# Relocation of the norm-statistics PSUM region and revised semaphore ordering in the ScalarE norm phases and the Pool attention setup

A Trainium2 kernel in raw Bass, reviewed for correctness before it was run.

## The reference

~~~python
import jax, jax.numpy as jnp
from jax import lax
import numpy as np
D_MODEL = 1024
BATCH = 1
SEQ = 1024
DEPTH = 2
N_A = DEPTH // 2
N_B = DEPTH - N_A
RET_HEADS = 4
RET_QK_DIM = D_MODEL // RET_HEADS
RET_V_DIM = 2 * D_MODEL // RET_HEADS
RET_CHUNK = 128
ROPE_BASE = 10000.0
RET_IN_WIDTH = 2 * RET_HEADS * RET_QK_DIM + 2 * RET_HEADS * RET_V_DIM
FOX_HEADS = 16
FOX_HEAD_DIM = D_MODEL // FOX_HEADS
Q_BLOCK = 128
FORGET_BIAS_CENTER = 2.0
D_FF = 4 * D_MODEL
EPS = 1e-6
MAX_POS_OFFSET = 4096
kernel_name = "yoco_retention_forgetting_attention_adaln"
def rms_norm(x, gain):
    xf = x.astype(jnp.float32)
    y = xf * lax.rsqrt(jnp.mean(xf * xf, axis=-1, keepdims=True) + EPS)
    return (y * gain.astype(jnp.float32)).astype(x.dtype)
def ada_modulate(x, gain, shift, scale):
    return rms_norm(x, gain) * (1 + scale[:, None, :]) + shift[:, None, :]
def rotary(x, positions):
    half = x.shape[-1] // 2
    inv_freq = ROPE_BASE ** (-jnp.arange(half, dtype=jnp.float32) / half)
    ang = positions.astype(jnp.float32)[..., None] * inv_freq
    cos = jnp.cos(ang)[:, :, None, :]
    sin = jnp.sin(ang)[:, :, None, :]
    xf = x.astype(jnp.float32)
    x1, x2 = xf[..., :half], xf[..., half:]
    out = jnp.concatenate([x1 * cos - x2 * sin, x1 * sin + x2 * cos], axis=-1)
    return out.astype(x.dtype)
def retention(q, k, v, gammas):
    B, S, H, Dk = q.shape
    Dv = v.shape[-1]
    C = RET_CHUNK
    NC = S // C
    dt = q.dtype
    k = k * (Dk ** -0.5)
    qc = q.reshape(B, NC, C, H, Dk).transpose(1, 0, 3, 2, 4)
    kc = k.reshape(B, NC, C, H, Dk).transpose(1, 0, 3, 2, 4)
    vc = v.reshape(B, NC, C, H, Dv).transpose(1, 0, 3, 2, 4)
    log_g = jnp.log(gammas.astype(jnp.float32))
    idx = jnp.arange(C, dtype=jnp.float32)
    rel = idx[:, None] - idx[None, :]
    intra_decay = jnp.where(rel >= 0, jnp.exp(log_g[:, None, None] * jnp.maximum(rel, 0.0)), 0.0)
    q_decay = jnp.exp(log_g[:, None] * (idx + 1.0))
    k_decay = jnp.exp(log_g[:, None] * (C - 1.0 - idx))
    chunk_decay = jnp.exp(log_g * C)
    scores = jnp.einsum('nbhqd,nbhkd->nbhqk', qc, kc) * intra_decay
    intra = jnp.einsum('nbhqk,nbhkv->nbhqv', scores.astype(dt), vc).astype(jnp.float32)
    def step(state, inp):
        q_i, k_i, v_i = inp
        cross = jnp.einsum('bhqd,bhdv->bhqv', q_i.astype(jnp.float32), state) * q_decay[None, :, :, None]
        upd = jnp.einsum('bhkd,bhkv->bhdv', (k_i.astype(jnp.float32) * k_decay[None, :, :, None]),
                         v_i.astype(jnp.float32))
        return state * chunk_decay[None, :, None, None] + upd, cross
    state0 = jnp.zeros((B, H, Dk, Dv), jnp.float32)
    _, cross = lax.scan(step, state0, (qc, kc, vc))
    out = intra + cross
    return out.transpose(1, 0, 3, 2, 4).reshape(B, S, H, Dv).astype(dt)
def retention_mixer(h, positions, w_in, norm_gain, w_out, gammas):
    B, S, _ = h.shape
    proj = h @ w_in
    qk_w = RET_HEADS * RET_QK_DIM
    v_w = RET_HEADS * RET_V_DIM
    q, k, v, g = jnp.split(proj, [qk_w, 2 * qk_w, 2 * qk_w + v_w], axis=-1)
    q = rotary(q.reshape(B, S, RET_HEADS, RET_QK_DIM), positions)
    k = rotary(k.reshape(B, S, RET_HEADS, RET_QK_DIM), positions)
    v = v.reshape(B, S, RET_HEADS, RET_V_DIM)
    y = retention(q, k, v, gammas)
    y = rms_norm(y, norm_gain).reshape(B, S, v_w)
    return (jax.nn.silu(g) * y) @ w_out
def shared_kv(x, c_act, kv_norm_gain, kv_w_ada, kv_b_ada, kv_w, forget_bias, k_norm_gain):
    B, S, D = x.shape
    shift, scale = jnp.split(c_act @ kv_w_ada + kv_b_ada, 2, axis=-1)
    h = ada_modulate(x, kv_norm_gain, shift, scale)
    kvf = h @ kv_w
    k, v, f = jnp.split(kvf, [D, 2 * D], axis=-1)
    k = rms_norm(k.reshape(B, S, FOX_HEADS, FOX_HEAD_DIM), k_norm_gain)
    v = v.reshape(B, S, FOX_HEADS, FOX_HEAD_DIM)
    log_f = jax.nn.log_sigmoid(f.astype(jnp.float32) + forget_bias.astype(jnp.float32))
    f_cum = jnp.cumsum(log_f, axis=1)
    return k, v, f_cum
def forgetting_attention(q, k, v, f_cum):
    B, S, H, Dh = q.shape
    NB = S // Q_BLOCK
    scale = Dh ** -0.5
    k_pos = jnp.arange(S)
    fk = f_cum.transpose(0, 2, 1)
    qb = q.reshape(B, NB, Q_BLOCK, H, Dh).transpose(1, 0, 3, 2, 4)
    fq = fk.reshape(B, H, NB, Q_BLOCK).transpose(2, 0, 1, 3)
    def block(args):
        q_blk, fq_blk, blk = args
        logits = jnp.einsum('bhqd,bkhd->bhqk', q_blk, k).astype(jnp.float32) * scale
        logits = logits + fq_blk[..., None] - fk[:, :, None, :]
        q_pos = blk * Q_BLOCK + jnp.arange(Q_BLOCK)
        causal = k_pos[None, :] <= q_pos[:, None]
        logits = jnp.where(causal, logits, -jnp.inf)
        p = jax.nn.softmax(logits, axis=-1).astype(v.dtype)
        return jnp.einsum('bhqk,bkhd->bqhd', p, v)
    out = lax.map(block, (qb, fq, jnp.arange(NB)))
    return out.transpose(1, 0, 2, 3, 4).reshape(B, S, H, Dh)
def fox_mixer(h, k, v, f_cum, w_in, q_norm_gain, w_out):
    B, S, D = h.shape
    q, og = jnp.split(h @ w_in, 2, axis=-1)
    q = rms_norm(q.reshape(B, S, FOX_HEADS, FOX_HEAD_DIM), q_norm_gain)
    y = forgetting_attention(q, k, v, f_cum).reshape(B, S, D)
    return (jax.nn.sigmoid(og) * y) @ w_out
def sq_relu_mlp(h, w1, w2):
    return jnp.square(jax.nn.relu(h @ w1)) @ w2
def setup_inputs(seed: int = 0) -> dict:
    key = jax.random.key(seed)
    ks = jax.random.split(key, 24)
    f32 = jnp.float32
    D = D_MODEL
    def w(k, shape, fan_in, s=1.0):
        return jax.random.normal(k, shape, f32) * (s * fan_in ** -0.5)
    def gain(k, shape):
        return 1.0 + 0.02 * jax.random.normal(k, shape, f32)
    x = jax.random.normal(ks[0], (BATCH, SEQ, D), f32)
    c = jax.random.normal(ks[1], (BATCH, D), f32)
    offset = jax.random.randint(ks[2], (BATCH, 1), 0, MAX_POS_OFFSET, dtype=jnp.int32)
    positions = offset + jnp.arange(SEQ, dtype=jnp.int32)[None, :]
    return {
        "x": x,
        "c": c,
        "positions": positions,
        "norm_mix_gain": gain(ks[3], (DEPTH, D)),
        "norm_mlp_gain": gain(ks[4], (DEPTH, D)),
        "w_ada": w(ks[5], (DEPTH, D, 6 * D), D, 0.5),
        "b_ada": 0.02 * jax.random.normal(ks[6], (DEPTH, 6 * D), f32),
        "w_mlp_in": w(ks[7], (DEPTH, D, D_FF), D),
        "w_mlp_out": w(ks[8], (DEPTH, D_FF, D), D_FF),
        "ret_w_in": w(ks[9], (N_A, D, RET_IN_WIDTH), D),
        "ret_norm_gain": gain(ks[10], (N_A, RET_HEADS, RET_V_DIM)),
        "ret_w_out": w(ks[11], (N_A, RET_HEADS * RET_V_DIM, D), RET_HEADS * RET_V_DIM),
        "kv_norm_gain": gain(ks[12], (D,)),
        "kv_w_ada": w(ks[13], (D, 2 * D), D, 0.5),
        "kv_b_ada": 0.02 * jax.random.normal(ks[14], (2 * D,), f32),
        "kv_w": w(ks[15], (D, 2 * D + FOX_HEADS), D),
        "forget_bias": FORGET_BIAS_CENTER + 0.1 * jax.random.normal(ks[16], (FOX_HEADS,), f32),
        "k_norm_gain": gain(ks[17], (FOX_HEAD_DIM,)),
        "fox_w_in": w(ks[18], (N_B, D, 2 * D), D),
        "q_norm_gain": gain(ks[19], (N_B, FOX_HEAD_DIM)),
        "fox_w_out": w(ks[20], (N_B, D, D), D),
    }
def reference(x, c, positions, norm_mix_gain, norm_mlp_gain, w_ada, b_ada, w_mlp_in, w_mlp_out,
              ret_w_in, ret_norm_gain, ret_w_out, kv_norm_gain, kv_w_ada, kv_b_ada, kv_w,
              forget_bias, k_norm_gain, fox_w_in, q_norm_gain, fox_w_out):
    c_act = jax.nn.silu(c)
    gammas = 1.0 - jnp.power(2.0, -5.0 - jnp.arange(RET_HEADS, dtype=jnp.float32))
    k_sh = v_sh = f_sh = None
    for layer in range(DEPTH):
        if layer == N_A:
            k_sh, v_sh, f_sh = shared_kv(x, c_act, kv_norm_gain, kv_w_ada, kv_b_ada, kv_w,
                                         forget_bias, k_norm_gain)
        ada = c_act @ w_ada[layer] + b_ada[layer]
        sh1, sc1, g1, sh2, sc2, g2 = jnp.split(ada, 6, axis=-1)
        h = ada_modulate(x, norm_mix_gain[layer], sh1, sc1)
        if layer < N_A:
            mix = retention_mixer(h, positions, ret_w_in[layer], ret_norm_gain[layer],
                                  ret_w_out[layer], gammas)
        else:
            j = layer - N_A
            mix = fox_mixer(h, k_sh, v_sh, f_sh, fox_w_in[j], q_norm_gain[j], fox_w_out[j])
        x = x + g1[:, None, :] * mix
        h = ada_modulate(x, norm_mlp_gain[layer], sh2, sc2)
        x = x + g2[:, None, :] * sq_relu_mlp(h, w_mlp_in[layer], w_mlp_out[layer])
    return x
_drawn_inputs = setup_inputs
def setup_inputs(seed=0):
    import zlib
    import numpy as np
    out = dict(_drawn_inputs(seed))
    spreads = {}
    factors = {'norm_mix_gain': 7.494,
     'norm_mlp_gain': 4.746,
     'ret_norm_gain': 8.0,
     'kv_norm_gain': 31.413,
     'kv_b_ada': 8.0,
     'forget_bias': 8.0,
     'k_norm_gain': 32.922,
     'q_norm_gain': 32.906}
    for name, (base, spread) in spreads.items():
        noise = np.random.default_rng([zlib.crc32(name.encode()), seed]).standard_normal(out[name].shape)
        drawn = base * np.exp(spread * noise) if base else spread * noise
        out[name] = __import__('jax').numpy.asarray(drawn.astype(out[name].dtype))
    for name, factor in factors.items():
        out[name] = (out[name] * factor).astype(out[name].dtype)
    return out
~~~

## The kernel before

This version failed with a data race:

~~~text
PsumBankConflict: PSUM bank conflict (core 0): PE WRITE(ps) and the earlier DVE READ(ps) both use PSUM bank 4, partitions 0-31, and nothing orders them: the earlier instruction is DVE instruction #464 and engine PE is only synchronized with DVE instructions through #463. Two engines may not access one 2048-byte PSUM bank within the same 32-partition quadrant at the same time, reads included and whether or not their bytes overlap (here partitions 0-127 on DVE and 0-127 on PE): the bank is one single-ported RAM per partition and the hardware does not arbitrate. On trn2 the NEFF runs to completion and NRT reports TRAINIUM_NC_ERROR_TYPE_PSUM_COLLISION (NRT_EXEC_COMPLETED_WITH_ERR, code 1004), a colliding read can return corrupted data and a colliding Activation or DVE write is mostly dropped; measured for every pairing of a PE write, an Activation read or write and a DVE read or write in one block, clean across quadrants and across banks. Order the two with a semaphore wait, or put them on different banks. (neuron-cc's scheduler fences such pairs, in a pass concourse does not run; Tile serializes the accesses to each PSUM bank.)
[cut]
~~~

Parts that the change does not touch are left out, as marked.

~~~python
from contextlib import ExitStack
import numpy as np
import concourse.bass as bass
from concourse import mybir
ALU = mybir.AluOpType
ACT = mybir.ActivationFunctionType
AX = mybir.AxisListType
F32 = mybir.dt.float32
F32R = mybir.dt.float32r
BF16 = mybir.dt.bfloat16
I32 = mybir.dt.int32
P = 128
D = 1024
S = 1024
KT = D // P
HALF = 512
D_FF = 4 * D
RET_HEADS = 4
RET_DK = D // RET_HEADS
RET_DV = 2 * D // RET_HEADS
VT = RET_DV // P
FOX_HEADS = 16
FOX_DH = D // FOX_HEADS
EPS = 1e-6
MASK = -1e30
W_QK, W_V, W_G = 0, 8, 16
W_RET = 24
W_MLP0 = 32
W_FK, W_FV = 64, 68
W_FQ, W_OG = 72, 76
W_FOX = 80
# ... lines 32 to 36 left out
E_QK, E_V, E_G, E_FK, E_FV, E_FQ, E_OG = 16, 80, 80, 144, 176, 176, 208
T_V, T_FK, T_FV, T_FQ = 16, 144, 144, 208
# ... lines 39 to 55 left out
def build(nc, x, vec_a, vec_b, forget_bias, positions, w_ada, kv_w_ada, w_mlp_in, w_mlp_out, ret_w_in,
          ret_w_out, kv_w, fox_w_in, fox_w_out, ret_decay, out):
    with ExitStack() as ctx:
        def sem(name):
            return ctx.enter_context(nc.semaphore(name))
        def sb(name, shape, dt=F32):
            return ctx.enter_context(nc.sbuf_tensor(name, shape, dt))
        def region(nbytes, *layouts):
            base, sets = nc.sbuf_base, []
            for layout in layouts:
                with ExitStack() as scope:
                    sets.append([scope.enter_context(nc.sbuf_tensor(n, s, d)) for n, s, d in layout])
                    assert nc.sbuf_base - base <= nbytes + 64, (layout[0][0], nc.sbuf_base - base)
            sb(f"region_of_{layouts[0][0][0]}", [P, nbytes // 4])
            return sets
        xT = sb("xT", [P, KT, S])
        (h_hi, h_lo), (rq, rk, rv, rg, rdec, rs), (fq, fk, fv, fog, pt1), (out_stage,) = region(
            64 * 1024,
            [("h_hi", [P, KT, S], F32R), ("h_lo", [P, KT, S], F32R)],
            [("rq", [P, 2, S], F32), ("rk", [P, 2, S], F32), ("rv", [P, 8, RET_DV], F32),
             ("rg", [P, VT, S], F32), ("rdec", [P, S], F32), ("rs", [P, 2, HALF], F32)],
            [("fq", [P, 2, 2, S], F32), ("fk", [P, 2, 2, S], F32), ("fv", [P, 2, 8, 192], F32),
             ("fog", [P, S], F32), ("pt1", [P, 8, HALF], F32)],
            [("out_stage", [P, 8, S], F32)])
        (z_hi, z_lo), (stage, cosT, sinT), (_, wf_hi, wf_lo) = region(
            32 * 1024,
            [("z_hi", [P, 4, S], F32R), ("z_lo", [P, 4, S], F32R)],
            [("stage", [P, 6, S], F32), ("cosT", [P, S], F32), ("sinT", [P, S], F32)],
            [("under_stage", [P, 6, S], F32), ("wf_hi", [P, KT, P], F32R), ("wf_lo", [P, KT, P], F32R)])
        w_raw = sb("w_raw", [P, 2, 2048])
        w_hi = sb("w_hi", [P, 2, 2048], F32R)
        w_lo = sb("w_lo", [P, 2, 2048], F32R)
        misc = sb("misc", [P, 5, S])
        rstd = sb("rstd", [P, S])
        ident = sb("ident", [P, P])
        mean_all = sb("mean_all", [P, P])
        mean_head = sb("mean_head", [P, P])
        one_col = sb("one_col", [P, 2])
        ident_b = sb("ident_b", [P, P], BF16)
        mask_b = sb("mask_b", [P, P], BF16)
        rows_a = sb("rows_a", [112, P])
        rows_b = sb("rows_b", [67, P])
        ada = sb("ada", [P, 112])
        bias_a = sb("bias_a", [P, 112])
        vec = sb("vec", [P, 67])
        c_act = sb("c_act", [P, KT])
        mod = sb("mod", [P, 5, KT])
        gain_now = sb("gain_now", [P, VT])
        neg_max = sb("neg_max", [P, 4])
        f_bias = sb("f_bias", [FOX_HEADS, 1])
        wf_raw = sb("wf_raw", [P, KT, FOX_HEADS])
        relu_out = misc[:, 2:4, :]
        sq_out = misc[:, 0:2, :]
        ada_raw = misc[:, 0:2, :]
        ada_acc = misc[:, 2, :]
        y_ret = misc[:, 0:2, :].rearrange("p a (b n) -> p (a b) n", n=HALF)
        y_sq = misc[:, 2, :].rearrange("p (b n) -> p b n", n=HALF)
        z_ret = misc[:, 3, :].rearrange("p (b n) -> p b n", n=HALF)
        rstd_ret = misc[:, 4, 0:HALF]
        probs = misc[:, 0:2, :]
        pt0 = misc[:, 2:4, :].rearrange("p a (b n) -> p (a b) n", n=HALF)
        y_fox = misc[:, 4, :]
        inv_sum = rstd[:, 0:HALF]
        MIX0_G, MLP_G, KV_G, RET_G, C_AT, KG, QG, FREQ = 0, 16, 32, 40, 56, 64, 65, 66
        ps = ctx.enter_context(nc.psum_tensor("ps", [P, 4, 2, HALF], F32))
        pair = [ps[:, b, :, :].rearrange("p a n -> p (a n)") for b in range(4)]
        bank = [ps[:, b // 2, b % 2, :] for b in range(8)]
        ada_ps = bank[6]
        stat_ps = pair[2]
        def scratch(name, shape):
            return nc.dram_tensor(name, shape, F32, kind="Internal").ap()
        qk_s = scratch("qk_s", (16, P, S))
        g_s = scratch("g_s", (16, P, S))
        v_s = scratch("v_s", (S, 2 * D))
        fk_s = scratch("fk_s", (8, P, S))
        fq_s = scratch("fq_s", (8, P, S))
        og_s = scratch("og_s", (8, P, S))
        fv_s = scratch("fv_s", (S, D))
        fc_s = scratch("fc_s", (2, FOX_HEADS, S))
        const_step, const_ready = sem("const_step"), sem("const_ready")
        small_loaded, pos_loaded, wf_loaded = sem("small_loaded"), sem("pos_loaded"), sem("wf_loaded")
        stage_dma = [sem(f"stage_dma{i}") for i in range(8)]
        w_loaded = [sem(f"w_loaded{i}") for i in range(2)]
        ada_loaded = [sem(f"ada_loaded{i}") for i in range(2)]
        hi_done, lo_done = sem("hi_done"), sem("lo_done")
        w_begun = sem("w_begun")
        a_full, a_free = sem("a_full"), sem("a_free")
        d_full, d_free = sem("d_full"), sem("d_free")
        sq_ready, sq_used, stat_full = sem("sq_ready"), sem("sq_used"), sem("stat_full")
        var_ready, rstd_done = sem("var_ready"), sem("rstd_done")
        xn_ready, h_hi_done, h_lo_done = sem("xn_ready"), sem("h_hi_done"), sem("h_lo_done")
        dve_step, act_step = sem("dve_step"), sem("act_step")
        vec_ps, vec_sb, c_done, mod_done = sem("vec_ps"), sem("vec_sb"), sem("c_done"), sem("mod_done")
        ada_acc_done, ada_ps_done, ada_read = sem("ada_acc_done"), sem("ada_ps_done"), sem("ada_read")
        angle_ready, trig_done = sem("angle_ready"), sem("trig_done")
        rot_done = sem("rot_done")
        t_full, t_copied = sem("t_full"), sem("t_copied")
        hsq_ready, hsum_full = sem("hsq_ready"), sem("hsum_full")
        hvar_read = sem("hvar_read")
        hvar_ready, hrstd_done = sem("hvar_ready"), sem("hrstd_done")
        hn_done = sem("hn_done")
        z_ready, z_hi_done, z_lo_done = sem("z_ready"), sem("z_hi_done"), sem("z_lo_done")
        ret_loaded, ret_g_loaded, att_done = sem("ret_loaded"), sem("ret_g_loaded"), sem("att_done")
        score_full, score_done = sem("score_full"), sem("score_done")
        y_full, y_copied, y_squared, y_used = sem("y_full"), sem("y_copied"), sem("y_squared"), sem("y_used")
        ysq_used, yvar_full, yvar_ready, yrstd_done = (
            sem("ysq_used"), sem("yvar_full"), sem("yvar_ready"), sem("yrstd_done"))
        wf_hi_done, wf_lo_done, wf_zero = sem("wf_hi_done"), sem("wf_lo_done"), sem("wf_zero")
        f_z, f_abs, f_ln, f_cum, f_saved = sem("f_z"), sem("f_abs"), sem("f_ln"), sem("f_cum"), sem("f_saved")
        aug_ones = sem("aug_ones")
        fox_loaded = [sem(f"fox_loaded{i}") for i in range(2)]
        og_loaded, og_used = sem("og_loaded"), sem("og_used")
        logit_full, max_done, exp_done = sem("logit_full"), sem("max_done"), sem("exp_done")
        pt_full, pt_copied = sem("pt_full"), sem("pt_copied")
        pv_full, pv_read = sem("pv_full"), sem("pv_read")
        inv_done = sem("inv_done")
        out_done = sem("out_done")
        blocks = [(hf, b, max(P * b, HALF * hf), HALF * (hf + 1) - max(P * b, HALF * hf))
                  for hf in range(2) for b in range(4 * hf + 4)]
        NB = len(blocks)
        def in_w(w):
            return w.rearrange("(k p) n -> p k n", p=P)
        def in_part(t, slot, u, k):
            return t[:, slot, k * 256 + u * P:k * 256 + (u + 1) * P]
        def out_part(t, slot, m, k):
# ... lines 181 to 184 left out
        T_SLOT = 4
# ... lines 186 to 250 left out
        def _(pool):
# ... lines 252 to 260 left out
            for t in range(8):
                pool.dma_start(xin[t], x[t * P:(t + 1) * P, :]).then_inc(stage_dma[t], 16)
            pool.dma_start(misc[:, 3, :].bitcast(I32), positions.partition_broadcast(P))\
                .then_inc(pos_loaded, 16)
# ... lines 265 to 267 left out
            def spill(slot, dst, waited, value):
                wait_run(waited, value)
                pool.dma_start(dst, stage[:, slot, :]).then_inc(stage_dma[slot], 16)
            def v_tiles(dst, unit):
                return dst.rearrange("(b p) n -> p b n", p=P)[:, :, bass.ds(unit * P, P)]
            def spill_v(slot, dst, value):
                wait_run(t_copied, value)
                pool.dma_start(dst, stage[:, slot, :].rearrange("p (b n) -> p b n", n=P))\
                    .then_inc(stage_dma[slot], 16)
            with pool.Fori(0, 4) as i:
                for j in range(4):
                    spill(j, qk_s[bass.ds(i * 4 + j, 1)].rearrange("a p n -> p (a n)"),
                          rot_done, i * 2 + (j // 2 + 1))
            with pool.Fori(0, 4) as i:
                for j in range(4):
                    spill_v(T_SLOT + j % 2, v_tiles(v_s, i * 4 + j), i * 4 + (j + 1))
            with pool.Fori(0, 4) as i:
                for j in range(4):
                    spill(j, g_s[bass.ds(i * 4 + j, 1)].rearrange("a p n -> p (a n)"),
                          a_free, i * 4 + (A_G + j + 1))
            for j in range(4):
                pool.wait_ge(stage_dma[j], E_FK)
            for j in range(2):
                pool.wait_ge(stage_dma[T_SLOT + j], T_FK)
            def load_head(h):
                def tiles(src, first, n):
                    return src[bass.ds(first, n)].rearrange("a p n -> p a n")
                pool.dma_start(rq[:], tiles(qk_s, h * 2, 2)).then_inc(ret_loaded, 16)
                pool.dma_start(rk[:], tiles(qk_s, h * 2 + 8, 2)).then_inc(ret_loaded, 16)
                pool.dma_start(rdec[:], ret_decay[bass.ds(h, 1)].rearrange("a p n -> p (a n)"))\
                    .then_inc(ret_loaded, 16)
                pool.dma_start(rv[:], v_s.rearrange("(b p) n -> p b n", p=P)[:, :, bass.ds(h * RET_DV, RET_DV)])\
                    .then_inc(ret_loaded, 16)
            def load_gate(h):
                pool.dma_start(rg[:], g_s[bass.ds(h * VT, VT)].rearrange("a p n -> p a n"))\
                    .then_inc(ret_g_loaded, 16)
            load_head(0)
            load_gate(0)
            with pool.Fori(1, RET_HEADS) as h:
                wait_run(att_done, h)
                load_head(h)
                wait_run(y_used, h * 8)
                load_gate(h)
            with pool.Fori(0, 2) as i:
                for j in range(4):
                    spill(j, fk_s[bass.ds(i * 4 + j, 1)].rearrange("a p n -> p (a n)"),
                          hn_done, i * 4 + (j + 3))
            with pool.Fori(0, 2) as i:
                for j in range(4):
                    spill_v(T_SLOT + j % 2, v_tiles(fv_s, i * 4 + j), i * 4 + (16 + j + 1))
            pool.wait_ge(f_cum, 2)
            pool.dma_start(fc_s[0], misc[0:FOX_HEADS, 0, :]).then_inc(f_saved, 16)
            pool.dma_start(fc_s[1], misc[0:FOX_HEADS, 1, :]).then_inc(f_saved, 16)
            with pool.Fori(0, 2) as i:
                for j in range(4):
                    spill(j, fq_s[bass.ds(i * 4 + j, 1)].rearrange("a p n -> p (a n)"),
                          hn_done, i * 4 + (8 + j + 3))
            with pool.Fori(0, 2) as i:
                for j in range(4):
                    spill(j, og_s[bass.ds(i * 4 + j, 1)].rearrange("a p n -> p (a n)"),
                          a_free, i * 4 + (A_OG + j + 1))
            for j in range(4):
                pool.wait_ge(stage_dma[j], E_OG + 32)
            for j in range(2):
                pool.wait_ge(stage_dma[T_SLOT + j], T_FQ)
            pool.wait_ge(f_saved, 32)
            nc.gpsimd.memset(fq[64:66, :, :, :], 1.0).then_inc(aug_ones, 1)
            nc.gpsimd.memset(fk[64:66, :, :, :], 1.0).then_inc(aug_ones, 1)
            nc.gpsimd.memset(fv[:, :, :, 64:128], 1.0).then_inc(aug_ones, 1)
            pool.wait_ge(aug_ones, 3)
            def load_fox(pr, par):
                for hd in range(2):
                    def head_rows(src):
                        return src[bass.ds(pr, 1), 64 * hd:64 * hd + 64, :].rearrange("a p n -> p (a n)")
                    done = fox_loaded[par]
                    pool.dma_start(fq[0:64, par, hd, :], head_rows(fq_s)).then_inc(done, 16)
                    pool.dma_start(fk[0:64, par, hd, :], head_rows(fk_s)).then_inc(done, 16)
                    pool.dma_start(fq[64:65, par, hd, :], fc_s[0, bass.ds(pr * 2 + hd, 1), :]).then_inc(done, 16)
                    pool.dma_start(fk[65:66, par, hd, :], fc_s[1, bass.ds(pr * 2 + hd, 1), :]).then_inc(done, 16)
                    pool.dma_start(fv[:, par, :, 128 * hd:128 * hd + 64],
                                   fv_s.rearrange("(b p) n -> p b n", p=P)[:, :, bass.ds(pr * P + 64 * hd, 64)])\
                        .then_inc(done, 16)
            def load_og(pr):
                pool.dma_start(fog[:], og_s[bass.ds(pr, 1)].rearrange("a p n -> p (a n)")).then_inc(og_loaded, 16)
            load_fox(0, 0)
            load_og(0)
            load_fox(1, 1)
            with pool.Fori(0, 3) as i:
                for par in range(2):
                    wait_run(og_used, i * 2 + (par + 1))
                    load_og(i * 2 + (par + 1))
                    wait_run(pv_full, i * 8 + (par * 4 + 4))
                    load_fox(i * 2 + (par + 2), par)
            pool.wait_ge(og_used, 7)
            load_og(7)
        @block.scalar
        def _(act):
            step = Tally(act_step)
            def prep(p, slot, first=False):
                act.wait_ge(w_loaded[slot], (p // 2) * 16 + 16 if isinstance(p, int) else p * 8 + (16 - 8 * slot))
                if not first:
                    act.wait_ge(w_begun, p)
                nc.scalar.activation(w_hi[:, slot, :], w_raw[:, slot, :], ACT.Copy).then_inc(hi_done, 1)
            def squares(a, ready):
                for k in range(KT):
                    act.wait_ge(*ready(k))
                    if k >= 2:
                        act.wait_ge(sq_used, 8 * a + k - 1)
                    nc.scalar.activation(squared(a)[:, k % 2, :], xT[:, k, :], ACT.Square)\
                      .then_inc(sq_ready, 1)
            def root(a):
                act.wait_ge(var_ready, a + 1)
                nc.scalar.activation(rstd[:], rstd[:], ACT.Sqrt).then_inc(rstd_done, 1)
            def h_high(b, shift):
                act.wait_ge(mod_done, b + 1)
                for k in range(KT):
                    act.wait_ge(xn_ready, 8 * b + k + 1)
                    nc.scalar.activation(h_hi[:, k, :], stage[:, k % 2, :], ACT.Identity,
                                         scale=mod[:, b, k:k + 1], bias=ada[:, shift + k:shift + k + 1])\
                      .then_inc(h_hi_done, 1)
            def evac(job, j, slot_free, func=ACT.Copy):
                act.wait_ge(a_full, job + (j + 1))
                act.wait_ge(stage_dma[j], slot_free)
                nc.scalar.activation(stage[:, j, :], a_pair(job, j), func).then_inc(a_free, 1)
            def a_pair(job, j):
                base = job if isinstance(job, int) else job_parity
                return pair[(base + j) % 2]
            act.wait_ge(vec_sb, 2)
            nc.scalar.activation(c_act[:], vec[:, C_AT:C_AT + KT], ACT.Silu).then_inc(c_done, 1)
            for f in range(KT):
                act.wait_ge(a_full, f + 1)
                nc.scalar.activation(xT[:, f, :], pair[f % 2], ACT.Copy).then_inc(a_free, 1)
            squares(0, lambda k: (a_free, k + 1))
            prep(0, 0, first=True)
            act.wait_ge(angle_ready, 2)
            nc.scalar.activation(sinT[:], sinT[:], ACT.Sin).then_inc(trig_done, 1)
            nc.scalar.activation(cosT[:], cosT[:], ACT.Sin, scale=-1.0, bias=float(np.pi / 2)).then_inc(trig_done, 1)
            root(0)
            h_high(0, ADA0)
            def in_phase(trips, w_base, a_base, slot_base, per_body, func=ACT.Copy, first=False):
                nonlocal job_parity
                job_parity = a_base
                with act.Fori(0, trips) as i:
                    for j in range(4):
                        if j % 2 == 0:
                            prep(i * 2 + (w_base + j // 2 + 1), (j // 2 + 1) % 2,
                                 first=False)
                        evac(i * 4 + a_base, j, i * per_body + slot_base, func)
            job_parity = 0
            in_phase(4, W_QK, A_QK, E_QK, 16)
            in_phase(4, W_V, A_V, E_V, 0)
            in_phase(4, W_G, A_G, E_G, 16, ACT.Silu)
            with act.Fori(0, RET_HEADS) as h:
                def y_out(hf):
                    act.wait_ge(y_full, h * 2 + (hf + 1))
                    if hf == 1:
                        act.wait_ge(y_used, h * 8 + 4)
                    for v in range(VT):
                        nc.scalar.activation(y_ret[:, v, :], bank[v], ACT.Copy).then_inc(y_copied, 1)
                    for v in range(VT):
                        if v >= 2:
                            act.wait_ge(ysq_used, h * 4 + (2 * hf + v - 1))
                        act.wait_ge(y_copied, h * 8 + (4 * hf + v + 1))
                        nc.scalar.activation(y_sq[:, v % 2, :], y_ret[:, v, :], ACT.Square).then_inc(y_squared, 1)
# ... lines 432 to 441 left out
            def mlp(trips_from, trips, w_base, a_base, z_base, last=False):
                def slice_(s, fin=False):
                    for j in range(4):
                        if j % 2 == 0:
                            prep(s * 4 + (w_base + j // 2 + 1), (j // 2 + 1) % 2)
                        act.wait_ge(a_full, s * 4 + (a_base + j + 1))
                        act.wait_ge(z_ready, s * 4 + (z_base + j - 1))
                        nc.scalar.activation(relu_out[:, j % 2, :], pair[(a_base + j) % 2], ACT.Relu)\
                          .then_inc(a_free, 1)
                        act.wait_ge(a_free, s * 4 + (a_base + j + 1))
                        nc.scalar.activation(z_hi[:, j, :], relu_out[:, j % 2, :], ACT.Square)\
                          .then_inc(z_hi_done, 1)
                    prep(s * 4 + (w_base + 3), 1)
                    if not fin:
                        prep(s * 4 + (w_base + 4), 0)
                with act.Fori(0, trips) as s:
                    slice_(s)
                if last:
                    slice_(trips, fin=True)
            squares(1, lambda k: (d_free, D_MLP0 - 8 + k + 2))
            root(1)
            h_high(1, ADA0 + 24)
            mlp(0, 8, W_MLP0, A_MLP0, Z_MLP0)
            def head_norm_phase(trips, w_base, a_base, slot_base, u_base):
                def sqrt_of(u, j):
                    act.wait_ge(hvar_ready, u + (j + 1))
                    nc.scalar.activation(stage[:, T_SLOT + j % 2, :], stage[:, T_SLOT + j % 2, :], ACT.Sqrt)\
                      .then_inc(hrstd_done, 1)
                with act.Fori(0, trips) as i:
                    for j in range(4):
                        if j % 2 == 0:
                            prep(i * 2 + (w_base + j // 2 + 1), (j // 2 + 1) % 2)
                        act.wait_ge(a_full, i * 4 + (a_base + j + 1))
                        act.wait_ge(stage_dma[j], i * 16 + slot_base)
                        nc.scalar.activation(stage[:, j, :], pair[(a_base + j) % 2], ACT.Copy).then_inc(a_free, 1)
                        act.wait_ge(a_free, i * 4 + (a_base + j + 1))
                        act.wait_ge(hn_done, i * 4 + (u_base + j + 1))
                        nc.scalar.activation(stage[:, T_SLOT + j % 2, :], stage[:, j, :], ACT.Square)\
                          .then_inc(hsq_ready, 1)
                        if j:
                            sqrt_of(i * 4 + u_base, j - 1)
                    sqrt_of(i * 4 + u_base, 3)
            squares(2, lambda k: (d_free, D_FOX - 8 + k + 2))
            root(2)
            h_high(2, ADAKV)
            head_norm_phase(2, W_FK, A_FK, E_FK, 0)
            in_phase(2, W_FV, A_FV, E_FV, 0)
            act.wait_ge(wf_zero, 2)
            act.wait_ge(wf_loaded, 16)
            nc.scalar.activation(wf_hi[:, :, 0:FOX_HEADS], wf_raw[:], ACT.Copy).then_inc(wf_hi_done, 1)
            act.wait_ge(a_full, A_FF + 1)
            nc.scalar.activation(misc[0:FOX_HEADS, 0, :], pair[A_FF % 2][0:FOX_HEADS, :], ACT.Identity,
                                 bias=f_bias[:, 0:1]).then_inc(a_free, 1)
            act.wait_ge(f_abs, 1)
            nc.scalar.activation(misc[0:FOX_HEADS, 1, :], misc[0:FOX_HEADS, 1, :], ACT.Exp, scale=-1.0)
            step.add(nc.scalar.activation(misc[0:1, 4, 0:1], one_col[0:1, 0:1], ACT.Copy))
            act.wait_ge(act_step, step.now())
            nc.scalar.activation(misc[0:FOX_HEADS, 1, :], misc[0:FOX_HEADS, 1, :], ACT.Ln, bias=1.0)\
              .then_inc(f_ln, 1)
            act.wait_ge(a_full, A_FQ)
            h_high(3, ADA1)
            head_norm_phase(2, W_FQ, A_FQ, E_FQ, 8)
            in_phase(2, W_OG, A_OG, E_OG, 16, ACT.Sigmoid)
            def pt_copy(pr16, st):
                i = st % 8
                dst = (pt0 if i < 4 else pt1)[:, 0:i + 1, (i % 4) * P:(i % 4 + 1) * P]
                act.wait_ge(pt_full, pr16 + (st + 1))
                nc.scalar.activation(dst, pair[2].rearrange("p (b n) -> p b n", n=P)[:, 0:i + 1, :], ACT.Copy)\
                  .then_inc(pt_copied, 1)
            with act.Fori(0, 2) as g:
                with act.Fori(0, 2) as pp:
                    for par in range(2):
                        pr16 = g * 64 + pp * 32 + par * 16
                        for st in range(16):
                            w = P * (st % 8 + 1)
                            act.wait_ge(max_done, pr16 + (st + 1))
                            nc.scalar.activation(probs[:, st % 2, 0:w], pair[st % 2][:, 0:w], ACT.Exp,
                                                 bias=neg_max[:, st % 4:st % 4 + 1]).then_inc(exp_done, 1)
                            if st:
                                pt_copy(pr16, st - 1)
                        pt_copy(pr16, 15)
                        act.wait_ge(z_ready, g * 4 + pp * 2 + (Z_FOX + par + 1))
                        nc.scalar.activation(z_hi[:, bass.ds(pp * 2 + par, 1), :].rearrange("p a n -> p (a n)"),
                                             y_fox, ACT.Copy).then_inc(z_hi_done, 1)
                prep(g * 2 + (W_FOX + 1), 1)
                prep(g * 2 + (W_FOX + 2), 0)
            squares(3, lambda k: (d_free, D_MLP1 - 8 + k + 2))
            root(3)
            h_high(4, ADA1 + 24)
            mlp(0, 7, W_MLP1, A_MLP1, Z_MLP1, last=True)
            for t in range(8):
                act.wait_ge(a_full, A_OUT + t + 1)
                nc.scalar.activation(out_stage[:, t, :], pair[(A_OUT + t) % 2], ACT.Copy).then_inc(a_free, 1)
        @block.vector
        def _(dve):
            step = Tally(dve_step)
            TT, TS, STT = nc.vector.tensor_tensor, nc.vector.tensor_scalar, nc.vector.scalar_tensor_tensor
            def chain(ins):
                step.add(ins)
                dve.wait_ge(dve_step, step.now())
            def prep(p, slot):
                dve.wait_ge(hi_done, p + 1)
                TT(w_lo[:, slot, :], w_raw[:, slot, :], w_hi[:, slot, :].bitcast(F32), ALU.subtract)\
                    .then_inc(lo_done, 1)
            def ada_tile(chunk, k):
                dve.wait_ge(ada_loaded[k % 2], chunk * 64 + (16 * (k // 2) + 16))
                if k == 0:
                    ins = TS(ada_acc, ada_raw[:, 0, :], c_act[:, 0:1], None, ALU.mult)
                else:
                    dve.wait_ge(ada_acc_done, chunk * 8 + k)
                    ins = STT(out=ada_acc, in0=ada_raw[:, k % 2, :], scalar=c_act[:, k:k + 1], in1=ada_acc,
                              op0=ALU.mult, op1=ALU.add)
                ins.then_inc(ada_acc_done, 1)
            def ada_columns(chunk):
                dve.wait_ge(ada_ps_done, chunk + 1)
                cols = bass.ds(chunk * 8, 8)
                TT(ada[:, cols], ada_ps[:, 0:8], bias_a[:, cols], ALU.add).then_inc(ada_read, 1)
            def modulation(b, scale_at, gain_at):
# ... lines 560 to 562 left out
            def variance(a):
                dve.wait_ge(stat_full, a + 1)
                chain(TS(rstd[:], stat_ps, EPS, None, ALU.add))
                nc.vector.reciprocal(rstd[:], rstd[:]).then_inc(var_ready, 1)
            def normed(b, shift):
# ... lines 568 to 599 left out
            TWO_PI = 2 * np.pi
# ... lines 601 to 603 left out
            MAGIC, PI = 1.5 * 2 ** 23, 3.1415925
# ... lines 605 to 629 left out
            def rotary(unit, j):
                dve.wait_ge(a_free, unit + (A_QK + j + 2))
                x1, x2 = stage[:, j, :], stage[:, j + 1, :]
                t1, t2 = stage[:, T_SLOT, :], stage[:, T_SLOT + 1, :]
                step.add(TT(t1, x1, sinT[:], ALU.mult))
                chain(TT(t2, x2, sinT[:], ALU.mult))
# ... lines 636 to 649 left out
            def v_copy(n, j, slot_free):
                dve.wait_ge(t_full, n + (j + 1))
                dve.wait_ge(stage_dma[T_SLOT + j % 2], slot_free)
                nc.vector.tensor_copy(stage[:, T_SLOT + j % 2, :], pair[2]).then_inc(t_copied, 1)
            dve.wait_ge(rot_done, 8)
            with dve.Fori(0, 4) as i:
# ... lines 656 to 669 left out
            def add_job(job, m, gate):
                dve.wait_ge(d_full, job + (m + 1))
                STT(out=xT[:, m, :], in0=pair[2 + m % 2], scalar=ada[:, gate + m:gate + m + 1],
                    in1=xT[:, m, :], op0=ALU.mult, op1=ALU.add).then_inc(d_free, 1)
            dve.wait_ge(ada_read, 14)
# ... lines 675 to 758 left out
            def head_norms(trips, w_base, a_base, u_base, gain_at):
                def var(u, j):
                    t = stage[:, T_SLOT + j % 2, :]
                    dve.wait_ge(hsum_full, u + (j + 1))
                    TS(t, pair[2], EPS, None, ALU.add).then_inc(hvar_read, 1)
                    dve.wait_ge(hvar_read, u + (j + 2))
                    nc.vector.reciprocal(t, t).then_inc(hvar_ready, 1)
                def apply(u, j):
                    dve.wait_ge(hrstd_done, u + (j + 1))
                    STT(out=stage[:, j, :], in0=stage[:, j, :], scalar=vec[:, gain_at:gain_at + 1],
                        in1=stage[:, T_SLOT + j % 2, :], op0=ALU.mult, op1=ALU.mult).then_inc(hn_done, 1)
                with dve.Fori(0, trips) as i:
                    for j in range(4):
# ... lines 772 to 802 left out
            for j in range(4):
                dve.wait_ge(stage_dma[j], E_FV)
            norm(None, 3, ADA1 + 8, MIX0_G + 8, ADA1)
            chain(TS(vec[:, QG:QG + 1], vec[:, QG:QG + 1], float(FOX_DH) ** -0.5, None, ALU.mult))
            for j in range(2):
                dve.wait_ge(stage_dma[T_SLOT + j], T_FQ)
            head_norms(2, W_FQ, A_FQ, 8, QG)
            with dve.Fori(0, 2) as i:
                for j in (0, 2):
                    prep(i * 2 + (W_OG + j // 2 + 1), (j // 2 + 1) % 2)
            with dve.Fori(0, 2) as g:
                with dve.Fori(0, 2) as pp:
                    for par in range(2):
# ... lines 816 to 828 left out
                        for st in range(16):
                            w = P * (st % 8 + 1)
                            dve.wait_ge(logit_full, pr16 + (st + 1))
                            nc.vector.tensor_reduce(neg_max[:, st % 4:st % 4 + 1], pair[st % 2][:, 0:w],
                                                    AX.X, ALU.max, negate=True).then_inc(max_done, 1)
                            if st in (6, 10, 14):
# ... lines 835 to 855 left out
        def _(pe):
            MM = nc.tensor.matmul
# ... lines 858 to 890 left out
            def norm_sums(a):
                for k in range(KT):
                    pe.wait_ge(sq_ready, 8 * a + k + 1)
                    for hf in range(2):
                        m = MM(stat_ps[:, hf * HALF:(hf + 1) * HALF], mean_all[:],
                               squared(a)[:, k % 2, hf * HALF:(hf + 1) * HALF], start=k == 0, stop=k == KT - 1)
                    if k < KT - 1:
                        m.then_inc(sq_used, 1)
                m.then_inc(stat_full, 1)
            def ada_sums(chunk, first=False):
# ... lines 901 to 911 left out
            for f in range(KT):
                if f >= 2:
                    pe.wait_ge(a_free, f - 1)
                for t in range(8):
                    if f == 0:
                        pe.wait_ge(stage_dma[t], 16)
                    m = nc.tensor.transpose(pair[f % 2][:, t * P:(t + 1) * P], xin[t][:, f * P:(f + 1) * P], ident[:])
                m.then_inc(a_full, 1)
            pe.wait_ge(vec_sb, 2)
# ... lines 921 to 923 left out
            def v_transposes(a_job, n, j):
                pe.wait_ge(a_free, a_job + (j + 1))
                pe.wait_ge(t_copied, n + j) if not isinstance(n, int) or n + j > 0 else None
                for b in range(8):
                    m = nc.tensor.transpose(pair[2][:, b * P:(b + 1) * P], stage[:, j, b * P:(b + 1) * P], ident[:])
                m.then_inc(t_full, 1)
            def in_body(i, w_base, a_base, h_ready, after=None):
# ... lines 931 to 1016 left out
            def head_sums(u, j):
                pe.wait_ge(hsq_ready, u + (j + 1))
                pe.wait_ge(hvar_read, u + (j + 1))
                for hf in range(2):
                    cols = slice(hf * HALF, (hf + 1) * HALF)
                    m = MM(pair[2][:, cols], mean_head[:], stage[:, T_SLOT + j % 2, cols], start=True, stop=True)
                m.then_inc(hsum_full, 1)
            norm_sums(2)
# ... lines 1025 to 1039 left out
            with pe.Fori(0, 2) as g:
                with pe.Fori(0, 2) as pp:
                    for par in range(2):
                        pr16 = g * 64 + pp * 32 + par * 16
                        pr4 = g * 16 + pp * 8 + par * 4
                        pe.wait_ge(aug_ones, 3)
                        pe.wait_ge(d_free, g * 8 + (D_FOX + 1))
                        pe.wait_ge(fox_loaded[par], g * 320 + pp * 160 + 160)
                        def logits(st):
# ... lines 1049 to 1055 left out
                            c0 = HALF * (i // 4)
                            MM(pair[st % 2][:, c0:w], q, fk[0:66, par, hd, c0:w], start=True, stop=False)
                            MM(pair[st % 2][:, w - P:w], ident_b[:], mask_b[:], start=False, stop=True)\
                                .then_inc(logit_full, 1)
                        def transposes(st):
# ... lines 1061 to 1063 left out
                            for b in range(st % 8 + 1):
                                m = nc.tensor.transpose(pair[2][:, b * P:(b + 1) * P],
                                                        probs[:, st % 2, b * P:(b + 1) * P], ident[:])
                            m.then_inc(pt_full, 1)
# ... lines 1068 to 1092 left out
            for t in range(8):
                pe.wait_ge(a_free, A_OUT + t - 1)
                for f in range(KT):
                    if t == 0:
                        pe.wait_ge(d_free, D_END - 8 + f + 2)
                    m = nc.tensor.transpose(pair[(A_OUT + t) % 2][:, f * P:(f + 1) * P], xT[:, f, t * P:(t + 1) * P],
                                            ident[:])
                m.then_inc(a_full, 1)
def kernel(x, c, positions, norm_mix_gain, norm_mlp_gain, w_ada, b_ada, w_mlp_in, w_mlp_out, ret_w_in,
# ... lines 1102 to 1127 left out
    args = [nc.dram_tensor(k, v.shape, mybir.dt.from_np(v.dtype), kind="ExternalInput").ap()
            for k, v in arrays.items()]
    res = nc.dram_tensor("out", (S, D), F32, kind="ExternalOutput").ap()
# ... lines 1131 to 1134 left out
~~~

## The change

The norm statistics move from the PSUM pair shared with the output-projection jobs to `pair[0]`, so that a norm can start while VectorE is still adding the last projection tiles into `xT`. The `sq_used` wait is rebased to the seven increments that each norm really makes. ScalarE now waits for the `fv` spills before it reuses the two T slots for the query head norm. The three Pool memsets of the augmented rows are put in a strict order.

~~~diff
--- before.py
+++ after.py
@@ -120,9 +120,9 @@
         ps = ctx.enter_context(nc.psum_tensor("ps", [P, 4, 2, HALF], F32))
         pair = [ps[:, b, :, :].rearrange("p a n -> p (a n)") for b in range(4)]
         bank = [ps[:, b // 2, b % 2, :] for b in range(8)]
         ada_ps = bank[6]
-        stat_ps = pair[2]
+        stat_ps = pair[0]
         def scratch(name, shape):
             return nc.dram_tensor(name, shape, F32, kind="Internal").ap()
         qk_s = scratch("qk_s", (16, P, S))
         g_s = scratch("g_s", (16, P, S))
@@ -331,9 +331,11 @@
             for j in range(2):
                 pool.wait_ge(stage_dma[T_SLOT + j], T_FQ)
             pool.wait_ge(f_saved, 32)
             nc.gpsimd.memset(fq[64:66, :, :, :], 1.0).then_inc(aug_ones, 1)
+            pool.wait_ge(aug_ones, 1)
             nc.gpsimd.memset(fk[64:66, :, :, :], 1.0).then_inc(aug_ones, 1)
+            pool.wait_ge(aug_ones, 2)
             nc.gpsimd.memset(fv[:, :, :, 64:128], 1.0).then_inc(aug_ones, 1)
             pool.wait_ge(aug_ones, 3)
             def load_fox(pr, par):
                 for hd in range(2):
@@ -371,9 +373,9 @@
             def squares(a, ready):
                 for k in range(KT):
                     act.wait_ge(*ready(k))
                     if k >= 2:
-                        act.wait_ge(sq_used, 8 * a + k - 1)
+                        act.wait_ge(sq_used, 7 * a + k - 1)
                     nc.scalar.activation(squared(a)[:, k % 2, :], xT[:, k, :], ACT.Square)\
                       .then_inc(sq_ready, 1)
             def root(a):
                 act.wait_ge(var_ready, a + 1)
@@ -499,8 +501,10 @@
             nc.scalar.activation(misc[0:FOX_HEADS, 1, :], misc[0:FOX_HEADS, 1, :], ACT.Ln, bias=1.0)\
               .then_inc(f_ln, 1)
             act.wait_ge(a_full, A_FQ)
             h_high(3, ADA1)
+            for j in range(2):
+                act.wait_ge(stage_dma[T_SLOT + j], T_FQ)
             head_norm_phase(2, W_FQ, A_FQ, E_FQ, 8)
             in_phase(2, W_OG, A_OG, E_OG, 16, ACT.Sigmoid)
             def pt_copy(pr16, st):
                 i = st % 8
~~~

## The check

The check is the build for the chip, then a run in the instruction-level simulator with its race detector on. The run must end, and the outputs must be finite and agree with the reference within bounds. The ways it can end:

A. it passes
B. a data race: two accesses to the same memory (SBUF, PSUM or DRAM) that nothing orders, a PSUM bank conflict among them
C. a semaphore race: a wait that different increments can meet, or an increment or clear that is not ordered with a wait and can change what the wait sees
D. deadlock or hang: instructions wait on each other for ever, whether the build finds the cycle, the simulator stops, or the run times out
E. NaN or inf turns up in an output or on the way
F. wrong values: finite, but they differ from the reference by more than the check allows
G. a read of memory that was never written or still holds another tile's data, or an access out of bounds
H. the build refuses the kernel: no space, an operand or instruction that the hardware rules do not allow, or a check of the builder such as low-precision accumulation
I. the chip stops the program with an error

## The review, before the run

**Reported conflict.** Before the change, `norm_sums(1)` wrote bank 4, while `add_job` reads `pair[2 + m % 2]`. PE issues job m=7 once add m=5 is done, and the first square waits only for an early `d_free`. Add m=6 was therefore unordered. This fits DVE #464 against #463. With `stat_ps = pair[0]` (banks 0 and 1), the statistics no longer share a bank with the D jobs.

**New neighbours of `pair[0]`.** The bank × quadrant rule in the Trainium skill's PSUM page must now hold against the A jobs, `y_out` and the logits.
- Norm 0: ScalarE finishes all eight `xT` copies before `squares(0)` in its own order. PE waits `sq_ready` before it writes.
- Norm 1: the `y_out` reads of `bank[v]` precede `squares(1)` on ScalarE.
- Norm 2: the Relu reads precede `squares(2)` in the same way.
- Norm 3: the last even logits tile is st=14. VectorE reduces it, then ScalarE waits `max_done` and runs Exp. `squares(3)` comes later, so `sq_ready` carries both reads to PE.
- Next writer after a norm: an A job needs h. The chain is the `stat_ps` read, `var_ready`, `rstd_done`, `xn_ready`, `h_hi_done`, `h_lo_done`, then PE. It is closed.

**`pair[2]` without the statistics.**
- The first FK `head_sums` follows matmuls that need h, which VectorE prepares after its adds.
- The first FV transpose waits `a_free`. ScalarE got there past `hvar_ready` for unit 7, which follows that unit's `pair[2]` read.
- In attention, `d_free >= g * 8 + (D_FOX + 1)` covers all eight adds of the previous group if the base is 1. The other `d_free` waits use the same base.

**`sq_used`.** Only k<7 increments, so there are seven per norm. Square k needs use k-2, and the count then is 7a+(k-2)+1 = 7a+k-1, as written. The old form at a=2, k=7 asked for 22 when at most 21 exist, so ScalarE would have stuck. At a=3, k=7 the new value is 27 of 28, and PE reaches it after square 5. Slots 0 and 1 of the next norm are covered by the earlier `stat_full`, `var_ready` chain.

**T slots.** `stage_dma[4]` and `stage_dma[5]` receive 16 + 8·16 = 144 by the end of V, then 4·16 more for FV, giving 208 = `T_FQ`. Pool issues those spills before it waits for `f_cum`, so the new ScalarE wait closes no cycle. Without it, ScalarE could square into a slot still being read by DMA, because its `hn_done` target was already met by FK.

**Stage slots.** The counts 16, 80, 144, 176, 208 and 240 match the spills per phase.

**Pool.** The memset targets overlay `h_hi` and `h_lo`. The waits on `E_OG + 32` follow the OG evacuations, hence PE's last h reads. The three memsets reach 1, 2 and 3 in order, and the row DMAs start after 3. This also respects the GPSIMD page's warning that consecutive Pool instructions are not a barrier. Each `load_fox` makes ten increments of 16, matching PE's 160 per use. Reloads wait for `pv_full`.

**Head norm.** The waits imply two prior `hn_done` increments and one prior `hvar_read`. With those bases, every reuse of a T slot waits for the apply two units back.

**Attention.** Exp st follows `pt_copy(st-2)`, so a `probs` slot is free before it is rewritten. The `neg_max` ring of four is safe. The diagonal stays unmasked, so the maximum is finite and the row sum is at least about one.

**Build.** No shape or operand changes, and the earlier version built and ran as far as norm 1.

**Least trust.** The path from MLP0 to the output had not run in the version shown. The VectorE order of `prep` against `add_job` in the MLP, the PV reads and the forget-gate scratch are not visible. The q and k gains near 33 push logits to about 1000, so small projection errors matter, though the hi/lo split and fp32 logits should contain them.

Chances: A 0.60, B 0.14, C 0.04, D 0.07, E 0.02, F 0.10, G 0.01, H 0.01, I 0.01.

Forecast: A

## The result

The version passed the check.

## Why

**Bank conflict.** The earlier run decides the fault it names: PE wrote PSUM bank 4 while a DVE read of that bank was unordered. Bank 4 is the first half of `pair[2]`, the old `stat_ps`. `add_job` reads `in0=pair[2 + m % 2]`, so even tiles sit there. A norm may start early because `squares` waits on an early `d_free`, such as `D_MLP0 - 8 + k + 2`. The sums therefore shared a bank with a later add. This reading fits the message, which does not say which norm it was.

With `stat_ps = pair[0]` the sums use banks 0 and 1, and the adds stay in banks 4 to 7. Earlier readers of `pair[0]` now have to be finished:
- The `xT` copies, the `y_out` copies and the Relu reads precede the squares in ScalarE's code. `pe.wait_ge(sq_ready, 8 * a + k + 1)` carries them to PE.
- In attention the max read reaches ScalarE by `max_done`, and Exp follows it before `squares(3)`.
- The read of `stat_ps` by VectorE reaches the next matmul job through `var_ready`, `rstd_done`, `xn_ready`, `h_hi_done` and `h_lo_done`.

A slip to `pair[3]` would have put the sums on the banks of odd adds, including m=7, with the same early gate (not run).

**`sq_used`.** `if k < KT - 1` with KT = 8 gives seven increments per norm. Square k needs the use of square k-2, which brings the count to 7a + k - 1, exactly the new wait.

The old `8 * a + k - 1` was only tighter at a=1: it asked for 9 at k=2, and 7 + 2 = 9 can be reached. At a=2, k=2 it asked for 17. Two norms give 14, and squares 0 and 1 allow two more, so 16 is the most. ScalarE would wait for PE, and PE for `sq_ready` of square 2, which ScalarE had not issued. That is a deadlock by count (not run).

**T slots.** `stage_dma[4]` and `stage_dma[5]` reach 16 + 8 × 16 = 144 after V and 144 + 4 × 16 = 208 after FV, which is `T_FQ`. The query head norm opens with `hn_done` targets of 9 and 10. Pool's own FK waits, `i * 4 + (j + 3)`, end at 10, so FK already meets both.

Without the new ScalarE wait, none of the printed waits holds the first two squares behind the FV spills that read those slots (not run). VectorE had such a wait, but only on its own stream. Pool issues the FV spills before it waits for `f_cum`, so the new wait closes no visible cycle.

**Pool.** The memsets write disjoint places, and `pool.wait_ge(aug_ones, 3)` already stood before the loads. The new waits for 1 and 2 can be met in order. Whether they were needed is not shown.

**Numbers.** The pass shows that the output is finite and within bounds with head gains near 33. It gives no margin.

**Not settled.** No run leaves out one part of the change. The printed message of the earlier run names one conflict and no other fault, so the need for the other three parts rests on reading. The MLP order on VectorE, the PV reads and the job gates on PE are in lines left out. There the pass is the only evidence.

## On a chip

The pass does not show how the real activation tables behave: the Trainium skill's page "ScalarE: Activation LUTs" measures `exp` up to 165 ULP and `sqrt` up to 58 ULP off for inputs in [1,2), and nothing shown says how closely the simulator models that or how wide the error margin is. A run of this version on a chip is not shown.

## The review in hindsight

The review forecast the result. The deciding step was to treat `pair[0]` as a newly shared region and to check each norm's earlier readers and its next writer, instead of stopping once the reported bank was vacated. Recounting `stage_dma` up to `T_FQ` and checking that the new wait closes no cycle was the second.

Two points are looser than they could be, and neither changed the letter. On the old wait it wrote "at a=2, k=7 asked for 22 when at most 21 exist". The totals and the conclusion are right, but the stall comes earlier. At k=2 the wait asks for 17 while only squares 0 and 1 have been issued, so at most 16 can exist. Comparing with the norm's total can miss what can have happened by that point in the stream.

It also said that the Pool waits respect "the GPSIMD page's warning". That warning concerns an instruction which reads partitions that another core wrote. These memsets read nothing and write disjoint tensors, so it gives no reason for the two new waits.

## What to carry to other kernels

When a PSUM region is moved to cure a bank conflict, list every access to the new banks by another engine, read or write, before and after the moved use, and find the wait that orders each one with it. When a semaphore threshold is a multiple of the round, count the increments one round makes, then compare each wait with what can have been signalled by that point, not with the round's total. When a buffer passes from one phase to another, check every engine that writes it: a wait on one engine's stream does not by itself hold back another engine.
